# A change to a kernel

A Trainium2 kernel in Tile. Each change is traced through the code before it is run; then its result is given, and at the end why.

## The inputs

From the reference program:

~~~python
D_MODEL = 1024
BATCH = 1
SEQ = 1024
DEPTH = 1
N_ATT_HEADS = 4
ATT_DK = 64
ATT_DV = 2 * ATT_DK
ATT_QK_W = N_ATT_HEADS * 2 * ATT_DK
ATT_V_W = N_ATT_HEADS * ATT_DV
Q_BLOCK = 128
CHUNK = 128
SGU_GROUPS = 4
SGU_GROUP_DIM = 128
SGU_W = SGU_GROUPS * SGU_GROUP_DIM
IN_W = 2 * ATT_QK_W + ATT_V_W + 2 * SGU_W
BRANCH_W = ATT_V_W + SGU_W
N_EXPERTS = 16
CAP_FACTOR = 2
D_FF_EXPERT = 2048
EPS = 1e-6
kernel_name = "hybrid_diffattn_sgu_ec_moe_encoder"
_drawn_inputs = setup_inputs
def setup_inputs(seed: int = 0) -> dict:
    key = jax.random.key(seed)
    ks = jax.random.split(key, 24)
    f32 = jnp.float32
    L, D = DEPTH, D_MODEL
    nrm = lambda k, shape, scale: jax.random.normal(k, shape, f32) * scale
    return {
        "x": jax.random.normal(ks[0], (BATCH, SEQ, D), f32),
        "norm_mix_g": 1.0 + nrm(ks[1], (L, D), 0.02),
        "w_in": nrm(ks[2], (L, D, IN_W), D ** -0.5),
        "w_gate": nrm(ks[3], (L, D, 2 * D), D ** -0.5),
        "b_gate": nrm(ks[4], (L, 2 * D), 0.02),
        "lam_q1": nrm(ks[5], (L, ATT_DK), 0.1),
        "lam_k1": nrm(ks[6], (L, ATT_DK), 0.1),
        "lam_q2": nrm(ks[7], (L, ATT_DK), 0.1),
        "lam_k2": nrm(ks[8], (L, ATT_DK), 0.1),
        "subln_g": 1.0 + nrm(ks[9], (L, ATT_DV), 0.02),
        "sgu_ln_g": 1.0 + nrm(ks[10], (L, SGU_W), 0.02),
        "sgu_ln_b": nrm(ks[11], (L, SGU_W), 0.02),
        "sgu_w": nrm(ks[12], (L, SGU_GROUPS, CHUNK, CHUNK), CHUNK ** -0.5),
        "sgu_b": 1.0 + nrm(ks[13], (L, SGU_GROUPS, CHUNK), 0.02),
        "w_branch": nrm(ks[14], (L, BRANCH_W, D), (BRANCH_W // 2) ** -0.5),
        "w_out": nrm(ks[15], (L, D, D), D ** -0.5),
        "norm_ffn_g": 1.0 + nrm(ks[16], (L, D), 0.02),
        "w_router": nrm(ks[17], (L, D, N_EXPERTS), D ** -0.5),
        "w_e_gate": nrm(ks[18], (L, N_EXPERTS, D, D_FF_EXPERT), D ** -0.5),
        "w_e_up": nrm(ks[19], (L, N_EXPERTS, D, D_FF_EXPERT), D ** -0.5),
        "w_e_down": nrm(ks[20], (L, N_EXPERTS, D_FF_EXPERT, D), D_FF_EXPERT ** -0.5),
        "final_norm_g": 1.0 + nrm(ks[21], (D,), 0.02),
    }
def setup_inputs(seed=0):
    import zlib
    import numpy as np
    out = dict(_drawn_inputs(seed))
    spreads = {}
    factors = {'b_gate': 8.0,
     'lam_q1': 8.0,
     'lam_k2': 3.091,
     'subln_g': 5.011,
     'sgu_ln_g': 6.726,
     'sgu_ln_b': 7.367,
     'sgu_b': 7.644,
     'norm_ffn_g': 4.49,
     'final_norm_g': 2.749}
    for name, (base, spread) in spreads.items():
        noise = np.random.default_rng([zlib.crc32(name.encode()), seed]).standard_normal(out[name].shape)
        drawn = base * np.exp(spread * noise) if base else spread * noise
        out[name] = __import__('jax').numpy.asarray(drawn.astype(out[name].dtype))
    for name, factor in factors.items():
        out[name] = (out[name] * factor).astype(out[name].dtype)
    return out
~~~

## The kernel

This version passes the check below. Parts that the changes do not touch are left out, as marked.

~~~python
import math
from contextlib import ExitStack
import concourse.bass as bass
import concourse.tile as tile
from concourse import mybir
from concourse._compat import with_exitstack
F32 = mybir.dt.float32
F32R = mybir.dt.float32r
BF = mybir.dt.bfloat16
I32 = mybir.dt.int32
AF = mybir.ActivationFunctionType
OP = mybir.AluOpType
AX = mybir.AxisListType
S, D = 1024, 1024
H = 4
E, CAP = 16, 128
EPS = 1e-6
LAMBDA_INIT = 0.2
NSLOT = 32
NEXTRA = 16
POOLC = 768
GSA = (2,) * 10 + (3,) * 3 + (4,) * 3
MSA, ROOM, ROOM0, PF0, PF1, SA0 = 3, 36, 43, 9, 15, 1
WOS = (0, 0, 0, 0, 0, 1, 2, 3)
FY = 4
BGN, BG7, T1, T2, T3 = 4, 3, 2, 2, 4
LAG = 2
FILL = (5, 2, 1, 1) + (1, 0, 1, 0) * 7 + (1, 1, 1, 1, 1)
PU, PS_, PG, PV, PQK, PBS, PBA, PO = 0, 4, 8, 24, 28, 36, 40, 44
NPRE = 52
def slope(h):
    return 2.0 ** (-8.0 * (h + 1) / H)
def f32(ap):
    return ap.bitcast(F32)
@with_exitstack
def block_kernel(ctx, tc, x, wpre, wexp, cols, rows, sguw, out):
    nc = tc.nc
    ctx.enter_context(tc.manual_schedule())
    cst = ctx.enter_context(tc.tile_pool(name="cst", bufs=1))
    big = ctx.enter_context(tc.tile_pool(name="big", bufs=1))
    sml = ctx.enter_context(tc.tile_pool(name="sml", bufs=2))
    pre = ExitStack()
    prp = pre.enter_context(tc.tile_pool(name="prp", bufs=1))
    ext = ExitStack()
    extra = {"pool": ext.enter_context(tc.tile_pool(name="ext0", bufs=1))}
    psp = ctx.enter_context(tc.tile_pool(name="psp", bufs=1, space=bass.MemoryType.PSUM))
    drm = ctx.enter_context(tc.tile_pool(name="drm", bufs=1, space=bass.MemoryType.DRAM))
    def slot(shape, dt, name):
        return big.tile(shape, dt, name=name, tag="s", bufs=NSLOT)
    def slot2(shape, dt, name):
        return extra["pool"].tile(shape, dt, name=name, tag="s2", bufs=NEXTRA)
    def slot3(shape, dt, name):
        return extra["mid"].tile(shape, dt, name=name, tag="s3", bufs=8)
    def pbig(name, shape=(128, 1024)):
        return psp.tile(list(shape), F32, name=name, tag="P", bufs=3)
    def psml(name, shape=(128, 512)):
        return psp.tile(list(shape), F32, name=name, tag="t", bufs=2)
    mm = nc.tensor.matmul
    raw, hi, lo = {}, {}, {}
    state = {"load": 0, "split": 0, "live2": 0}
    where = {0: False, 1: False}
    NPIECE = NPRE + E * 48
    order, place = [], {}
    for j in range(E * 4 + 1):
        if j < E * 4:
            place["gu", j] = NPRE + len(order)
            order += [j * 12 + k for k in range(8)]
        if j > 0:
            place["down", j - 1] = NPRE + len(order)
            order += [(j - 1) * 12 + 8 + k for k in range(4)]
    def load(i):
        in2 = i >= NPRE and state["live2"] < NEXTRA
        state["live2"] += in2
        where[i] = in2
        t = (slot2 if in2 else slot3 if PBS < i < PBA else slot)([128, 1024], F32, "raw")
        src = wpre[i] if i < NPRE else wexp[order[i - NPRE]]
        nc.sync.dma_start(t, src)
        raw[i] = t
    def split(i):
        new = slot3 if PBS < i < PBA else slot
        h = new([128, 1024], F32R, "whi")
        l = new([128, 1024], F32R, "wlo")
        r = raw.pop(i)
        nc.scalar.activation(h, r, AF.Copy)
        nc.vector.tensor_sub(l, r, f32(h))
        hi[i], lo[i] = h, l
        state["live2"] -= where.pop(i)
    def advance(i, sa, ra, end=NPIECE):
        while state["load"] <= min(i + ra, end - 1):
            load(state["load"])
            state["load"] += 1
        while state["split"] <= min(i + sa, end - 1):
            split(state["split"])
            state["split"] += 1
    def stream(i, sa, room):
        while state["split"] <= min(i + sa, NPIECE - 1):
            if state["load"] == state["split"]:
                load(state["load"])
                state["load"] += 1
            split(state["split"])
            state["split"] += 1
        while state["load"] < NPIECE and state["load"] - state["split"] + 2 * (state["split"] - i) < room:
            load(state["load"])
            state["load"] += 1
    def take(i):
        return hi.pop(i), lo.pop(i)
    colt = cst.tile([128, 41 + 128], F32, name="colt")
    nc.gpsimd.dma_start(colt, cols)
    g_mix, b_gate, g_sub, g_ffn = colt[:, 0:8], colt[:, 8:24], colt[:, 24:25], colt[:, 25:33]
    g_fin = colt[:, 161:169]
    w_r = colt[:, 33:161].rearrange("p (k e) -> p k e", k=8)
    ramp = prp.tile([128, 128], F32, name="ramp")
    nc.gpsimd.iota(ramp, pattern=[[1, 128]], base=0, channel_multiplier=-1,
                   allow_small_or_imprecise_dtypes=True)
    ident = cst.tile([128, 128], F32, name="ident")
    nc.vector.tensor_scalar(ident, ramp, 0.0, None, op0=OP.is_equal)
    tri = cst.tile([128, 128], BF, name="tri")
    nc.vector.tensor_scalar(tri, ramp, 0.0, None, op0=OP.is_ge)
    ones_b = cst.tile([128, 128], BF, name="ones_b")
    nc.vector.memset(ones_b, 1.0)
    ones_f = cst.tile([128, 1], F32, name="ones_f")
    nc.vector.memset(ones_f, 1.0)
    slots_f = cst.tile([128, 128], F32, name="slots_f")
    nc.gpsimd.iota(slots_f, pattern=[[1, 128]], base=1, channel_multiplier=0,
                   allow_small_or_imprecise_dtypes=True)
    tabs = prp.tile([128, 1920], F32, name="tabs")
    nc.gpsimd.iota(tabs, pattern=[[1, 1920]], base=-896, channel_multiplier=-1,
                   allow_small_or_imprecise_dtypes=True)
    stat = cst.tile([128, 8, 8], F32, name="stat")
    acc_d = drm.tile([S, D], F32, name="acc_d")
    h2_d = drm.tile([S, D], F32, name="h2_d")
    gate_d = drm.tile([16, 128, 1024], F32, name="gate_d")
    stk_d = drm.tile([12, 128, 1024], F32R, name="stk_d")
    def bcast_row(t, lo_, n):
        nc.gpsimd.dma_start(t, bass.AP(tensor=rows.tensor, offset=rows.offset + lo_, ap=[[0, 128], [1, n]]))
    def rstd_of(dst, ssq, n, eng=None):
        nc.vector.tensor_scalar(dst, ssq, 1.0 / n, EPS, op0=OP.mult, op1=OP.add)
        nc.vector.reciprocal(dst, dst)
        nc.scalar.activation(dst, dst, AF.Sqrt)
    xt = []
    for t in range(8):
        v = slot([128, 1024], F32, "x")
        nc.sync.dma_start(v, x[t * 128:(t + 1) * 128, :])
        xt.append(v)
        if t == 3:
            load(0)
            load(1)
            state["load"] = 2
    hT = [(slot2([128, 1024], F32R, "hTh"), slot2([128, 1024], F32R, "hTl")) for _ in range(8)]
    def norm_x(n):
        for t in range(4 * n, 4 * n + 4):
            j = slot([128, 1024], F32, "junk")
            nc.scalar.activation(j, xt[t], AF.Square, accum_out=stat[:, 0, t:t + 1])
            rstd_of(stat[:, 1, t:t + 1], stat[:, 0, t:t + 1], D)
            nc.vector.tensor_scalar(xt[t], xt[t], stat[:, 1, t:t + 1], None, op0=OP.mult)
    def turn_x(n, k):
        p = psml("pT")
        for j in range(4):
            nc.tensor.transpose(p[:, j * 128:(j + 1) * 128], xt[4 * n + j][:, k * 128:(k + 1) * 128], ident)
        h_, l_ = hT[k][0][:, n * 512:(n + 1) * 512], hT[k][1][:, n * 512:(n + 1) * 512]
        nc.scalar.activation(h_, p, AF.Copy, scale=g_mix[:, k:k + 1])
        nc.vector.scalar_tensor_tensor(l_, p, g_mix[:, k:k + 1], f32(h_), op0=OP.mult, op1=OP.subtract)
    def gemm_k(p, w, n, k):
        ks, ns = slice(k * 128, (k + 1) * 128), slice(n * 512, (n + 1) * 512)
        (wh, wl), (rhh, rhl) = w, hT[k]
        mm(p[:, ns], wh[:, ks], rhh[:, ns], start=(k == 0), stop=False)
        mm(p[:, ns], wh[:, ks], rhl[:, ns], start=False, stop=False)
        mm(p[:, ns], wl[:, ks], rhh[:, ns], start=False, stop=(k == 7))
    def gemm_t(p, w):
        (wh, wl) = w
        for k in range(8):
            ks = slice(k * 128, (k + 1) * 128)
            rhh, rhl = hT[k]
            for a, b, first, last in ((wh, rhh, k == 0, False), (wh, rhl, False, False),
                                      (wl, rhh, False, k == 7)):
                for n in range(2):
                    mm(p[:, n * 512:(n + 1) * 512], a[:, ks], b[:, n * 512:(n + 1) * 512], start=first, stop=last)
    def gemm_n(p, lhs, ws):
        for k in range(8):
            lh, ll = lhs(k)
            wh, wl = ws[k // 2]
            wh, wl = wh[:, (k % 2) * 512:(k % 2 + 1) * 512], wl[:, (k % 2) * 512:(k % 2 + 1) * 512]
            mm(p, lh, wh, start=(k == 0), stop=False)
            mm(p, lh, wl, start=False, stop=False)
            mm(p, ll, wh, start=False, stop=(k == 7))
    norm_x(0)
    advance(PU, 0, 1)
    uT = []
    def u_out(p):
        u = slot([128, 1024], F32, "uT")
        nc.scalar.activation(u, p, AF.Gelu)
        uT.append(u)
    pu0, pu1 = pbig("pu"), pbig("pu")
    w0 = take(PU)
    for k in range(8):
        turn_x(0, k)
# ... lines 197 to 200 left out
    gemm_k(pu0, w0, 0, 7)
    w1 = take(PU + 1)
    norm_x(1)
    for k in range(8):
# ... lines 205 to 217 left out
    swt = slot([128, 4, 128], F32, "swt")
    nc.gpsimd.dma_start(swt, sguw)
    xt = w0 = w1 = None
    for b in range(2, 4):
        advance(PU + b, b - 1, b + 2)
        p = pbig("pu")
        gemm_t(p, take(PU + b))
        if b == 2:
            u_out(pu0)
# ... lines 227 to 229 left out
    def col_tok(t):
        return lambda k: (hT[k][0][:, t * 128:(t + 1) * 128], hT[k][1][:, t * 128:(t + 1) * 128])
    advance(PS_, 3, 5)
    ws = [take(PS_ + j) for j in range(4)]
    sn = []
    for t in range(8):
        p = psml("psn") if t % 2 else pbig("psn", (128, 512))
        v = slot([128, 512], F32, "sn")
        gemm_n(p, col_tok(t), ws)
        nc.scalar.activation(v, p, AF.Gelu, accum_out=stat[:, 2, t:t + 1])
        nc.vector.tensor_scalar(stat[:, 3, t:t + 1], stat[:, 2, t:t + 1], -1.0 / 512, None, op0=OP.mult)
        nc.vector.tensor_scalar(v, v, stat[:, 3, t:t + 1], None, op0=OP.add)
        jk = slot([128, 512], F32, "junk")
        nc.scalar.activation(jk, v, AF.Square, accum_out=stat[:, 4, t:t + 1])
        sn.append(v)
        if t >= 4:
            advance(PG, min(t - 4, 2), 4)
    ws = None
    rstd_of(stat[:, 5, :], stat[:, 4, :], 512)
    def norm_s(t):
        nc.vector.scalar_tensor_tensor(sn[t], sn[t], stat[:, 5, t:t + 1], lng[:, 0], op0=OP.mult, op1=OP.mult)
        nc.vector.tensor_add(sn[t], sn[t], lng[:, 1])
    lam = cst.tile([128, 4], F32, name="lam")
    lj = prp.tile([128, 64], F32, name="lj")
    for j in range(2):
        o = 512 + 128 * j
        nc.vector.scalar_tensor_tensor(lj, sgub[:, o:o + 64], 1.0, sgub[:, o + 64:o + 128], op0=OP.mult,
                                       op1=OP.mult, accum_out=lam[:, j:j + 1])
    def gate_block(b):
        advance(PG + b, GSA[b], GSA[b] + 3)
        p = pbig("pg")
        gemm_t(p, take(PG + b))
        g = slot([128, 1024], F32, "gst")
        nc.scalar.activation(g, p, AF.Sigmoid, bias=b_gate[:, b:b + 1])
        nc.gpsimd.dma_start(gate_d[b], g)
    bT = uT
    def spatial(g):
        p = pbig("pz")
        for c in range(8):
            mm(p[:, c * 128:(c + 1) * 128], sn[c][:, g * 128:(g + 1) * 128], swt[:, g, :], start=True, stop=True)
        z = slot([128, 8, 128], F32, "z")
        nc.vector.tensor_tensor(z, p.rearrange("p (c t) -> p c t", c=8),
                                sgub[:, None, g * 128:(g + 1) * 128].to_broadcast([128, 8, 128]), op=OP.add)
        nc.vector.tensor_mul(uT[g], uT[g], z.rearrange("p c t -> p (c t)"))
    for b in range(16):
# ... lines 275 to 278 left out
        if b == 2:
            nc.scalar.activation(tabs, tabs, AF.Abs)
            nc.scalar.activation(tabs, tabs, AF.Copy, scale=-1.0)
        if 2 <= b < 6:
            spatial(b - 2)
    sn = None
    nc.scalar.activation(lam[:, 0:2], lam[:, 0:2], AF.Exp)
    nc.vector.tensor_sub(lam[:, 2:3], lam[:, 1:2], lam[:, 0:1])
    nc.vector.tensor_scalar(lam[:, 2:3], lam[:, 2:3], -LAMBDA_INIT, None, op0=OP.add)
    advance(PV, 3, 6)
    ws = [take(PV + j) for j in range(4)]
    vv = [(slot([128, 8, 128], F32R, "vh"), slot([128, 8, 128], F32R, "vl")) for _ in range(H)]
    for tp in range(4):
        if tp:
            advance(PQK - 1, 1 if tp < 3 else 2, 4, PBS)
        p = pbig("pv")
        for j in range(2):
            gemm_n(p[:, j * 512:(j + 1) * 512], col_tok(2 * tp + j), ws)
        pr = p.rearrange("p (a h d) -> p a h d", a=2, h=H)
        for h, (vh, vl) in enumerate(vv):
            nc.scalar.activation(vh[:, 2 * tp:2 * tp + 2], pr[:, :, h], AF.Copy)
            nc.vector.tensor_sub(vl[:, 2 * tp:2 * tp + 2], pr[:, :, h], f32(vh[:, 2 * tp:2 * tp + 2]))
    ws = None
    bhl = []
    def split_b(g):
        bh, bl = slot([128, 1024], F32R, "bh"), slot([128, 1024], F32R, "bl")
        nc.scalar.activation(bh, bT[g], AF.Copy)
        nc.vector.tensor_sub(bl, bT[g], f32(bh))
        bT[g] = None
        bhl.append((bh, bl))
    stk = {}
    for pos, h in enumerate(reversed(range(H))):
        st = [slot([128, 1024], F32R, f"st{j}") for j in range(4)]
        for j, sc in enumerate((0.125 / slope(h), 1.0)):
            advance(PQK + 2 * pos + j, 1, 3, PBS + 1)
            p = pbig("pqk")
            gemm_t(p, take(PQK + 2 * pos + j))
            hi_, lo_ = st[2 * j], st[2 * j + 1]
            nc.scalar.activation(hi_, p, AF.Copy, scale=sc)
            nc.vector.scalar_tensor_tensor(lo_, p, sc, f32(hi_), op0=OP.mult, op1=OP.subtract)
# ... lines 319 to 328 left out
    attp = extra["mid"] = att.enter_context(tc.tile_pool(name="attp", bufs=1))
    oT = []
    steps = [(h, qt) for h in range(H) for qt in range(8)]
    PR, AA, AT, ZZ = {}, {}, {}, {}
    ssq = cst.tile([128, 32], F32, name="ssq")
    zall = cst.tile([128, 2, 32], F32, name="zall")
# ... lines 335 to 348 left out
    def biasmax(i, c):
        h, qt = steps[i]
        if c == 0:
            ZZ[i] = sml.tile([128, 8], F32, name="zz", bufs=4)
        s = slot([128, 1024], F32, "sc")
        nc.vector.tensor_tensor_reduce(s, PR[i][c], tabs[:, 896 - qt * 128:1920 - qt * 128], -slope(h), 3.0e38,
                                       op0=OP.add, op1=OP.min, accum_out=ZZ[i][:, c:c + 1])
        PR[i][c] = s
    def expo(i, c):
        s = PR[i][c]
        nc.scalar.activation(s, s, AF.Exp, bias=ZZ[i][:, c:c + 1], scale=-1.0, accum_out=zall[:, c, i:i + 1])
    def factor(i):
        zz = ZZ[i]
        nc.vector.reciprocal(zz[:, 2:3], zall[:, 1, i:i + 1])
        nc.vector.scalar_tensor_tensor(zz[:, 3:4], zz[:, 2:3], zall[:, 0, i:i + 1], lam[:, 2:3], op0=OP.mult,
                                       op1=OP.mult)
    def weight(i):
        zz = ZZ.pop(i)
        p0, p1 = PR.pop(i)
        a, b = slice(0, POOLC), slice(POOLC, 1024)
        nc.gpsimd.tensor_tensor(p1[:, a], p1[:, a], zz[:, 3:4].to_broadcast([128, POOLC]), op=OP.mult)
        nc.gpsimd.tensor_tensor(p0[:, a], p0[:, a], p1[:, a], op=OP.add)
        nc.vector.scalar_tensor_tensor(p0[:, b], p1[:, b], zz[:, 3:4], p0[:, b], op0=OP.mult, op1=OP.add)
        AA[i] = p0
    def turn(i):
        a = AA[i]
        p = pbig("pA", (128, 8, 128))
        for k in range(8):
            nc.tensor.transpose(p[:, k, :], a[:, k * 128:(k + 1) * 128], ident)
        AA[i] = p
    def a_hi(i):
        qt = steps[i][1]
        if qt % 2 == 0:
            AT[0] = attp.tile([128, 8, 256], F32R, name="aTh", bufs=2)
            AT[1] = attp.tile([128, 8, 256], F32R, name="aTl", bufs=2)
        q2 = (qt % 2) * 128
        nc.scalar.activation(AT[0][:, :, q2:q2 + 128], AA[i], AF.Copy)
    def a_lo(i):
        h, qt = steps[i]
        q2 = (qt % 2) * 128
        nc.vector.tensor_sub(AT[1][:, :, q2:q2 + 128], AA.pop(i), f32(AT[0][:, :, q2:q2 + 128]))
        if qt % 2 == 1:
            for part in range(2):
                todo.append((h, qt // 2, AT[0], AT[1], part))
    todo = []
    OA = {}
# ... lines 395 to 412 left out
    def gate_in(b):
        g = (slot3 if mids[0] else slot)([128, 1024], F32, "gin")
        nc.sync.dma_start(g, gate_d[b])
        return g
    late = []
    mids = [True]
    def flush():
        while late:
            f, *args = late.pop(0)
            f(*args)
    def finish(m, ns, p, dt):
        nc.vector.tensor_mul(m[:, ns], m[:, ns], p)
        if ns.stop == 1024:
            (nc.sync if dt < 6 else nc.gpsimd).dma_start(gate_d[8 + dt], m)
# ... lines 427 to 445 left out
    g_sub8 = cst.tile([128, 1], F32, name="g_sub8")
    nc.vector.tensor_scalar(g_sub8, g_sub, 1.0 - LAMBDA_INIT, None, op0=OP.mult)
    zinv = cst.tile([128, 32], F32, name="zinv")
    ahl = []
    def squares(h):
        sq = slot([128, 1024], F32, "sq")
        nc.scalar.activation(sq, oT[h], AF.Square)
        return sq
    def sumsq(hs, sqs):
        p = pbig("pq", (128, 32))
        for h, sq in zip(hs, sqs):
            for j in range(8):
                mm(p[:, h * 8 + j:h * 8 + j + 1], sq[:, j * 128:(j + 1) * 128], ones_f, start=True,
                   stop=True)
        c = slice(8 * hs[0], 8 * hs[-1] + 8)
        nc.vector.reciprocal(zinv[:, c], zall[:, 0, c])
        nc.vector.tensor_tensor(ssq[:, c], p[:, c], zinv[:, c], op=OP.mult)
        nc.vector.tensor_mul(ssq[:, c], ssq[:, c], zinv[:, c])
        rstd_of(ssq[:, c], ssq[:, c], 128)
        nc.vector.tensor_mul(ssq[:, c], ssq[:, c], zinv[:, c])
# ... lines 466 to 482 left out
    SQ = {}
# ... lines 484 to 498 left out
        for _ in range(FILL[i + 1] if i >= 0 else 0):
# ... lines 500 to 521 left out
    for _ in range(4):
# ... lines 523 to 525 left out
    for _ in fill:
# ... lines 527 to 533 left out
    extra["pool"] = moe.enter_context(tc.tile_pool(name="ext1", bufs=1))
    srp = moe.enter_context(tc.tile_pool(name="srp", bufs=1))
    mT = [(slot2([128, 8, 128], F32R, "mh"), slot2([128, 8, 128], F32R, "ml")) for _ in range(8)]
    state["live2"] = 16
    def branch_a(p, w, dt, ks):
        for k in ks:
            o = (dt % 2) * 512 + k * 128
            for c, (x_, y_) in enumerate(((0, 0), (0, 1), (1, 0))):
                for n in range(2):
                    ns = slice(n * 512, n * 512 + 512)
                    mm(p[:, ns], w[x_][:, o:o + 128], ahl[k][y_][:, ns], start=(k == 0 and c == 0),
                       stop=(k == 3 and c == 2))
    P, W, G = {}, {}, {}
    def mix(d):
        ga, gb = G[d]
        nc.vector.tensor_mul(ga, ga, P.pop(d))
        (nc.gpsimd if d < 6 else nc.vector).tensor_tensor(ga, ga, gb, op=OP.add)
    def spread(d):
        ga, gb = G.pop(d)
        for t, (mh, ml) in enumerate(mT):
            nc.scalar.activation(mh[:, d, :], ga[:, t * 128:(t + 1) * 128], AF.Copy)
            nc.vector.tensor_sub(ml[:, d, :], ga[:, t * 128:(t + 1) * 128], f32(mh[:, d, :]))
# ... lines 556 to 559 left out
        P[dt] = pbig("pya")
# ... lines 561 to 582 left out
    P = W = None
# ... lines 584 to 586 left out
    wr = cst.tile([128, 8, 16], F32, name="wr")
# ... lines 588 to 590 left out
    def prefetch(n):
        for _ in range(n):
            load(state["load"])
            state["load"] += 1
    aux = cst.tile([128, 8, 16, 5], BF, name="aux")
    tmp = srp.tile([128, 8, 16], F32, name="auxt")
# ... lines 597 to 600 left out
    affw = srp.tile([128, 8, 32], F32, name="affw")
    nc.vector.memset(affw, 0.0)
    aff = affw[:, :, 0:16]
    theta = cst.tile([16, 1], F32, name="theta")
    sgn = cst.tile([64, 1], F32, name="sgn")
    nc.vector.memset(sgn, -1.0)
    nc.vector.memset(sgn[0:32], 1.0)
    def sort_steps(t, n):
# ... lines 609 to 611 left out
        cur = srp.tile([64, 128], F32, name="row", bufs=2)
        nc.vector.tensor_scalar(cur[:rows_], pt[:rows_], sgn[:rows_] if t == 0 else -1.0, None, op0=OP.mult)
        yield
        dst = srp.tile([64, 128], F32, name="srt", bufs=3)
        for r in range(16):
            yield
            nc.vector.max(dst[:rows_, 8 * r:8 * r + 8], cur[:rows_])
            if r < 15:
                yield
                nx = srp.tile([64, 128], F32, name="srw", bufs=4)
# ... lines 622 to 625 left out
    def merge_steps(t):
        o = SRT.pop(t)
        if t % 2 and t < 6:
            v = srp.tile([16, 128], F32, name="bit", bufs=4)
# ... lines 630 to 632 left out
        m = srp.tile([16, 128], F32, name="bit", bufs=4)
        nc.vector.scalar_tensor_tensor(m, o, -1.0, TOP[0], op0=OP.mult, op1=OP.max)
        d = 64 if t < 7 else 0
        while d:
            nx = srp.tile([16, 128], F32, name="bit", bufs=4)
# ... lines 638 to 641 left out
            yield
            nc.vector.tensor_tensor(b[:, :, 1], a[:, :, 0], a[:, :, 1], op=OP.min)
            m = nx
            d //= 2
        TOP[0] = m
    SRT, TOP, SG, MG = {}, [None], [], []
    merged = [0]
    def start_sort(t, n):
        g = sort_steps(t, n)
        next(g)
        SG.append(g)
    turn_of = [0]
    def bg(n):
        for _ in range(n):
            if TOP[0] is None and 0 in SRT:
                TOP[0] = SRT.pop(0)
            if not MG and merged[0] + 1 in SRT and TOP[0] is not None:
                merged[0] += 1
                MG.append(merge_steps(merged[0]))
            gens = [(SG, g) for g in SG] + [(MG, g) for g in MG]
            if not gens:
                return
            turn_of[0] += 1
            of, g = gens[turn_of[0] % len(gens)]
            if next(g, gens) is gens:
                of.remove(g)
    X2, RT = {}, {}
    def load_x(t):
        xr = slot([128, 1024], F32, "xr")
        nc.sync.dma_start(xr, x[t * 128:(t + 1) * 128, :])
        X2[t] = xr
    def out_k(p, t, k, n0, nn):
        mh, ml = mT[t]
        wh, wl = wo[k]
        for a, b, f, l in ((mh, wh, k == 0, False), (mh, wl, False, False), (ml, wh, False, k == 7)):
            for n in range(nn):
                mm(p[:, n * 512:(n + 1) * 512], a[:, k, :], b[:, (n0 + n) * 512:(n0 + n + 1) * 512],
                   start=f, stop=l)
    def route_a(t, h0=0, nh=2):
        xr = X2[t]
        cs = slice(h0 * 512, (h0 + nh) * 512)
        if h0 == 0:
            RT[t] = (slot([128, 8, 128], F32, "xT"), slot([128, 1024], F32, "h2"),
                     sml.tile([128, 8], F32, name="rs", bufs=3))
        xT, h2, rs = RT[t]
        pt = pbig("pxT", (128, 4 * nh, 128))
        for k in range(4 * nh):
            nc.tensor.transpose(pt[:, k, :], xr[:, h0 * 512 + k * 128:h0 * 512 + (k + 1) * 128], ident)
        if nh == 1:
            nc.scalar.activation(xT[:, 4 * h0:4 * h0 + 4], pt, AF.Copy)
        nc.scalar.activation(h2[:, cs], xr[:, cs], AF.Square, accum_out=rs[:, 6 * h0:6 * h0 + 1])
        if nh == 2:
            nc.scalar.activation(xT, pt, AF.Copy)
        if h0 == 1:
            nc.vector.tensor_add(rs[:, 0:1], rs[:, 0:1], rs[:, 6:7])
        if h0 + nh == 2:
            rstd_of(rs[:, 1:2], rs[:, 0:1], D)
            nc.gpsimd.tensor_tensor(h2, xr, rs[:, 1:2].to_broadcast([128, 1024]), op=OP.mult)
            nc.gpsimd.tensor_tensor(h2, h2, gfb, op=OP.mult)
            nc.gpsimd.dma_start(h2_d[t * 128:t * 128 + 128, :], h2)
    PL = {}
    def logits(t, ks):
        xT = RT[t][0]
        if ks[0] == 0:
            PL[t] = psml("pl", (128, 16))
        for k in ks:
            mm(PL[t], xT[:, k, :], wr[:, k, :], start=(k == 0), stop=(k == 7))
    def route_b(t, n=0):
        rs = RT.pop(t)[2]
        pl = PL.pop(t)
        nc.vector.tensor_reduce(rs[:, 2:3], pl, axis=AX.X, op=OP.max)
        nc.vector.scalar_tensor_tensor(rs[:, 3:4], rs[:, 2:3], -1.0, rs[:, 1:2], op0=OP.mult, op1=OP.mult)
        nc.scalar.activation(aff[:, t, :], pl, AF.Exp, bias=rs[:, 3:4], scale=rs[:, 1:2], accum_out=rs[:, 4:5])
        bg(n)
        nc.vector.reciprocal(rs[:, 5:6], rs[:, 4:5])
        nc.vector.tensor_scalar(aff[:, t, :], aff[:, t, :], rs[:, 5:6], None, op0=OP.mult)
    def store_x(t):
        nc.gpsimd.dma_start(acc_d[t * 128:t * 128 + 128, :], X2[t])
    load_x(0)
    prefetch(PF0)
    for t in range(7):
        load_x(t + 1)
        p = pbig("po")
        for k in range(8):
            if k == 7 and t in (2, 4, 6):
                start_sort(t - 2, 2)
            if k == 2 and t > 0:
                route_a(t - 1)
            if k == 5 and t > 0:
                logits(t - 1, range(8))
                route_b(t - 1, 4)
# ... lines 733 to 735 left out
        store_x(t)
        state["live2"] -= 2
        prefetch(2)
    P = [pbig("po", (128, 512)) for _ in range(2)]
# ... lines 740 to 763 left out
    start_sort(7, 1)
    while SG or MG or merged[0] < 7:
        bg(1)
    nc.vector.tensor_reduce(theta, TOP[0], axis=AX.X, op=OP.min)
    mT = wo = None
    state["live2"] -= 2
    prefetch(PF1)
    pth = psml("pth", (128, 16))
    nc.tensor.transpose(pth, theta.to_broadcast([16, 128]), ident[:16, :16])
    thbb = pth[:, None, :].to_broadcast([128, 8, 16])
    gt = cst.tile([128, 8, 16], BF, name="gt")
    eq = cst.tile([128, 8, 16], BF, name="eq")
    nc.vector.tensor_tensor(gt, aff, thbb, op=OP.is_gt)
    nc.vector.tensor_tensor(eq, aff, thbb, op=OP.is_equal)
    def prefix(p, m, last, first=True):
        mm(p, tri, m, start=first, stop=False)
        for t in range(1, 8):
            mm(p[:, t:, :], ones_b, m[:, t - 1:t, :].to_broadcast([128, 8 - t, 16]), start=False,
               stop=last and t == 7)
    pg = psml("pc2", (128, 8, 16))
    prefix(pg, gt, True)
    pc = psml("pc", (128, 8, 16))
    for t in range(8):
        mm(pc, ones_b, gt[:, t:t + 1, :].to_broadcast([128, 8, 16]), start=(t == 0), stop=False)
    prefix(pc, eq, True, False)
    nc.vector.tensor_copy(aux[:, :, :, 2], aff)
    nc.vector.tensor_tensor(tmp, aff, aux[:, :, :, 2], op=OP.subtract)
    nc.vector.tensor_copy(aux[:, :, :, 3], tmp)
    nc.vector.tensor_tensor(aux[:, :, :, 4], tmp, aux[:, :, :, 3], op=OP.subtract)
    slotm = cst.tile([128, 8, 16], F32, name="slotm")
    sel = srp.tile([128, 8, 16], F32, name="sel")
    nc.vector.tensor_tensor(slotm, pg, gt, op=OP.mult)
    nc.vector.scalar_tensor_tensor(sel, pc, float(CAP), eq, op0=OP.is_le, op1=OP.mult)
    nc.vector.tensor_tensor(sel, pc, sel, op=OP.mult)
    nc.vector.tensor_add(slotm, slotm, sel)
    IDX, GV, XS, XT, HT, GU = {}, {}, {}, {}, {}, {}
    OH = {}
    def prep(e):
        oh = OH[e] = slot([128, 8, 128], BF, "oh")
        nc.vector.tensor_tensor(oh, slots_f[:, None, :].to_broadcast([128, 8, 128]),
                                slotm[:, :, e:e + 1].to_broadcast([128, 8, 128]), op=OP.is_equal)
    def gather(e):
        oh = OH.pop(e)
        pa = psml("pa", (128, 8))
        for t in range(8):
            mm(pa[:, 0:5], oh[:, t, :], aux[:, t, e, :], start=(t == 0), stop=(t == 7))
        ax = sml.tile([128, 8], F32, name="ax", bufs=3)
        nc.vector.tensor_copy(ax[:, 0:5], pa[:, 0:5])
        idx = sml.tile([128, 1], I32, name="idx", bufs=3)
        nc.vector.scalar_tensor_tensor(idx, ax[:, 0:1], 128.0, ax[:, 1:2], op0=OP.mult, op1=OP.add)
        nc.vector.tensor_add(ax[:, 5:6], ax[:, 2:3], ax[:, 3:4])
        nc.vector.tensor_add(ax[:, 6:7], ax[:, 5:6], ax[:, 4:5])
        xs = slot([128, 1024], F32, "xs")
        nc.gpsimd.indirect_dma_start(out=xs, out_offset=None, in_=h2_d[:, :],
                                     in_offset=bass.IndirectOffsetOnAxis(ap=idx[:, :1], axis=0))
        IDX[e], GV[e], XS[e] = idx, ax[:, 6:7], xs
    def xst(e, parts=(0, 1)):
        if parts[0] == 0:
            XT[e] = slot([128, 8, 128], F32R, "xh"), slot([128, 8, 128], F32R, "xl")
        xh, xl = XT[e]
        for j in parts:
            pt = psml("pxs", (128, 4, 128))
            for k in range(4):
                nc.tensor.transpose(pt[:, k, :], XS[e][:, (4 * j + k) * 128:(4 * j + k + 1) * 128], ident)
            js = slice(4 * j, 4 * j + 4)
            nc.scalar.activation(xh[:, js], pt, AF.Copy)
            nc.vector.tensor_sub(xl[:, js], pt, f32(xh[:, js]))
        if parts[-1] == 1:
            XS.pop(e)
    def gu(e, q, hooks):
        xh, xl = XT[e]
        p = pbig("pgu")
        base = place["gu", e * 4 + q]
        for k in range(8):
            if k in hooks:
                hooks[k]()
            stream(base + k, MSA, ROOM)
            wh, wl = take(base + k)
            for a, b, f, l in ((xh, wh, k == 0, False), (xh, wl, False, False), (xl, wh, False, k == 7)):
                for n in range(2):
                    mm(p[:, n * 512:(n + 1) * 512], a[:, k, :], b[:, n * 512:(n + 1) * 512], start=f, stop=l)
        hh = slot([128, 2, 512], F32, "hh")
        nc.scalar.activation(hh[:, 0], p[:, 0:512], AF.Silu)
        nc.vector.tensor_mul(hh[:, 1], hh[:, 0], p[:, 512:1024])
        HT[e, q] = hh
    Y = {}
    def turn_h(e, q):
        hh = HT[e, q]
        pt = psml("pht", (128, 4, 128))
        for f in range(4):
            nc.tensor.transpose(pt[:, f, :], hh[:, 1, f * 128:(f + 1) * 128], ident)
        ht = slot([128, 2, 4, 128], F32R, "ht")
        nc.scalar.activation(ht[:, 0], pt, AF.Copy)
        nc.vector.tensor_sub(ht[:, 1], pt, f32(ht[:, 0]))
        HT[e, q] = ht
    def down(e, q):
        ht = HT.pop((e, q))
        if q == 0:
            Y[e] = pbig("py")
        p = Y[e]
        base = place["down", e * 4 + q]
        for f in range(4):
            stream(base + f, MSA, ROOM)
            wh, wl = take(base + f)
            st, en = q == 0 and f == 0, q == 3 and f == 3
            for a, b, s_, l in ((0, wh, st, False), (0, wl, False, False), (1, wh, False, en)):
                for n in range(2):
                    mm(p[:, n * 512:(n + 1) * 512], ht[:, a, f, :], b[:, n * 512:(n + 1) * 512],
                       start=s_, stop=l)
        if q == 3 and e < E - 1:
            y = slot([128, 1024], F32, "y")
            nc.scalar.activation(y, p, AF.Copy, scale=GV[e])
            nc.gpsimd.indirect_dma_start(out=acc_d[:, :], out_offset=bass.IndirectOffsetOnAxis(
                ap=IDX[e][:, :1], axis=0), in_=y, in_offset=None, compute_op=OP.add)
            Y.pop(e)
    LAST = []
    def own_rows():
        e = E - 1
        y = slot([128, 1024], F32, "y")
        nc.vector.scalar_tensor_tensor(y, Y[e], GV[e], LAST[0], op0=OP.mult, op1=OP.add)
        j = slot([128, 1024], F32, "fj")
        rs = sml.tile([128, 8], F32, name="rs", bufs=3)
        nc.scalar.activation(j, y, AF.Square, accum_out=rs[:, 0:1])
        yield
        rstd_of(rs[:, 1:2], rs[:, 0:1], D)
        nc.vector.scalar_tensor_tensor(j, y, rs[:, 1:2], LAST[1], op0=OP.mult, op1=OP.mult)
        yield
        nc.gpsimd.indirect_dma_start(out=out[:, :], out_offset=bass.IndirectOffsetOnAxis(
            ap=IDX[e][:, :1], axis=0), in_=j, in_offset=None)
    def finals_in():
        gn = slot2([128, 1024], F32, "gn")
        p = pbig("pgn")
        for k in range(8):
            nc.tensor.transpose(p[:, k * 128:(k + 1) * 128], g_fin[:, k:k + 1].to_broadcast([128, 128]), ident)
        nc.scalar.activation(gn, p, AF.Copy)
        own = slot2([128, 1024], F32, "own")
        nc.gpsimd.indirect_dma_start(out=own, out_offset=None, in_=acc_d[:, :],
                                     in_offset=bass.IndirectOffsetOnAxis(ap=IDX[E - 1][:, :1], axis=0))
        LAST.extend((own, gn))
        for t in range(8):
            v = slot2([128, 1024], F32, "fx")
            nc.sync.dma_start(v, acc_d[t * 128:(t + 1) * 128, :])
            LAST.append(v)
    rsf = cst.tile([128, 2, 8], F32, name="rsf")
    def final_sum(t):
        j = slot([128, 1024], F32, "fj")
        nc.scalar.activation(j, LAST[2 + t], AF.Square, accum_out=rsf[:, 0, t:t + 1])
    def final_out(t):
        fx, gn = LAST[2 + t], LAST[1]
        c = slice(t, t + 1)
        rstd_of(rsf[:, 1, c], rsf[:, 0, c], D)
        nc.vector.scalar_tensor_tensor(fx, fx, rsf[:, 1, c], gn, op0=OP.mult, op1=OP.mult)
        nc.sync.dma_start(out[t * 128:(t + 1) * 128, :], fx)
    prep(0)
    gather(0)
    stream(NPRE, SA0, ROOM0)
    xst(0)
    prev = None
    for e in range(E):
        for q in range(4):
            hooks = {}
            if prev:
                hooks[4] = lambda p=prev: turn_h(*p)
            if e + 1 < E:
                hooks.update({0: {1: lambda: prep(e + 1), 6: lambda: gather(e + 1)},
                              2: {6: lambda: xst(e + 1, (0,))},
                              3: {2: lambda: xst(e + 1, (1,))}}.get(q, {}))
            elif q == 3:
                hooks[0] = finals_in
            gu(e, q, hooks)
            if (e, q) == (E - 1, 3):
                stream(NPIECE - 8, 8, ROOM)
            if prev:
                down(*prev)
            prev = (e, q)
    turn_h(*prev)
    final_sum(0)
    for t in range(FY):
        final_sum(t + 1)
        final_out(t)
    down(*prev)
    own = own_rows()
    next(own)
    for t in range(FY, 8):
        if t < 7:
            final_sum(t + 1)
        final_out(t)
        if t >= 6:
            next(own, None)
    moe.close()
def _pack(inputs):
    import numpy as np
    a = {k: np.asarray(v) for k, v in inputs.items()}
    w_in, w_gate, w_br, w_out = a["w_in"][0], a["w_gate"][0], a["w_branch"][0], a["w_out"][0]
    def cols(w):
        return [b.reshape(8, 128, 128).transpose(1, 0, 2).reshape(128, 1024)
                for b in np.split(w, w.shape[1] // 128, axis=1)]
    def wide(w):
        return [w[256 * j:256 * j + 256].reshape(2, 128, 512).transpose(1, 0, 2).reshape(128, 1024)
                for j in range(4)]
    def branch(w):
        v = w.reshape(4, 128, 4, 2, 128).transpose(2, 1, 3, 0, 4)
        return [v[j].reshape(128, 1024) for j in range(4)]
    q, k, v, u, s = (w_in[:, 512 * j:512 * j + 512] for j in range(5))
    qk = [m for pair in list(zip(cols(q), cols(k)))[::-1] for m in pair]
    pre = cols(u) + wide(s) + cols(w_gate) + wide(v) + qk + branch(w_br[512:]) + branch(w_br[:512]) \
        + [w_out[128 * j:128 * j + 128] for j in range(8)]
    wpre = np.stack(pre)
    ex = np.empty((E, 4, 12, 128, 1024), w_out.dtype)
    gate, up, down = a["w_e_gate"][0], a["w_e_up"][0], a["w_e_down"][0]
    ex[:, :, :8, :, :512] = gate.reshape(E, 8, 128, 4, 512).transpose(0, 3, 1, 2, 4)
    ex[:, :, :8, :, 512:] = up.reshape(E, 8, 128, 4, 512).transpose(0, 3, 1, 2, 4)
    ex[:, :, 8:] = down.reshape(E, 4, 4, 128, 1024)
    colv = np.concatenate([a["norm_mix_g"][0].reshape(8, 128).T, a["b_gate"][0].reshape(16, 128).T,
                           a["subln_g"][0].reshape(1, 128).T, a["norm_ffn_g"][0].reshape(8, 128).T,
                           a["w_router"][0].reshape(8, 128, 16).transpose(1, 0, 2).reshape(128, 128),
                           a["final_norm_g"].reshape(8, 128).T], axis=1)
    rowv = np.concatenate([a["sgu_ln_g"][0], a["sgu_ln_b"][0], a["sgu_b"][0].reshape(-1),
                           a["lam_q1"][0], a["lam_k1"][0], a["lam_q2"][0], a["lam_k2"][0],
                           a["norm_ffn_g"][0]])
    sguw = a["sgu_w"][0].transpose(2, 0, 1)
    return [("x", a["x"][0]), ("wpre", wpre), ("wexp", ex.reshape(E * 48, 128, 1024)), ("cols", colv),
            ("rows", rowv), ("sguw", sguw)]
def kernel(**inputs):
    import numpy as _np
    import concourse.bacc as _bacc
    from concourse.bass_utils import run_bass_kernel_spmd as _run
    nc = _bacc.Bacc("TRN2", target_bir_lowering=False, num_devices=1)
    arrays, args = {}, []
    for name, a in _pack(inputs):
        a = _np.ascontiguousarray(a)
        arrays[name] = a
        args.append(nc.dram_tensor(name, a.shape, mybir.dt.from_np(a.dtype), kind="ExternalInput").ap())
    args.append(nc.dram_tensor("out_0", (S, D), F32, kind="ExternalOutput").ap())
# ... lines 998 to 1002 left out
~~~

## The check

Each version is built for the chip and then run in the instruction-level simulator with its race detector on. The run must end, and the outputs must be finite and agree with the reference within bounds. A version can fail by a data race, a semaphore race, a deadlock, NaN or inf, wrong values, a read of memory that it has not written, or a refusal by the build. The simulator fills memory that was never written with NaN and refuses most reads of bytes that still belong to an earlier tile. Tile gives a tile its slot at its first write; tiles of one tag take their slots in the order in which the code first writes them, while other ready work may be reordered; a deadlock over slots is found when the kernel is built.

## Change 1, to the kernel above

~~~diff
--- before.py
+++ after.py
@@ -22,9 +22,9 @@
 GSA = (2,) * 10 + (3,) * 3 + (4,) * 3
 MSA, ROOM, ROOM0, PF0, PF1, SA0 = 3, 36, 43, 9, 15, 1
 WOS = (0, 0, 0, 0, 0, 1, 2, 3)
-FY = 4
 BGN, BG7, T1, T2, T3 = 4, 3, 2, 2, 4
 LAG = 2
+LEAD = 5
 FILL = (5, 2, 1, 1) + (1, 0, 1, 0) * 7 + (1, 1, 1, 1, 1)
 PU, PS_, PG, PV, PQK, PBS, PBA, PO = 0, 4, 8, 24, 28, 36, 40, 44
 NPRE = 52
@@ -93,6 +93,7 @@
             split(state["split"])
             state["split"] += 1
     def stream(i, sa, room):
+        sa += max(0, min(LEAD, (i - (NPIECE - 112)) // 16))
         while state["split"] <= min(i + sa, NPIECE - 1):
             if state["load"] == state["split"]:
                 load(state["load"])
@@ -859,61 +860,93 @@
     def down(e, q):
         ht = HT.pop((e, q))
         if q == 0:
-            Y[e] = pbig("py")
-        p = Y[e]
+            Y[e] = pbig("py") if e < E - 1 else [pbig("py", (128, 512)) for _ in range(2)]
         base = place["down", e * 4 + q]
-        for f in range(4):
-            stream(base + f, MSA, ROOM)
-            wh, wl = take(base + f)
-            st, en = q == 0 and f == 0, q == 3 and f == 3
-            for a, b, s_, l in ((0, wh, st, False), (0, wl, False, False), (1, wh, False, en)):
-                for n in range(2):
-                    mm(p[:, n * 512:(n + 1) * 512], ht[:, a, f, :], b[:, n * 512:(n + 1) * 512],
-                       start=s_, stop=l)
+        parts = ((0, 0), (0, 1), (1, 0))
+        if (e, q) != (E - 1, 3):
+            for f in range(4):
+                stream(base + f, MSA, ROOM)
+                w = take(base + f)
+                for c, (a, b) in enumerate(parts):
+                    for n in range(2):
+                        p = Y[e][:, n * 512:(n + 1) * 512] if e < E - 1 else Y[e][n]
+                        mm(p, ht[:, a, f, :], w[b][:, n * 512:(n + 1) * 512],
+                           start=q == 0 and f == 0 and c == 0, stop=q == 3 and f == 3 and c == 2)
+                if e == E - 1:
+                    next(FIN, None)
+        else:
+            ws = [take(base + f) for f in range(4)]
+            for n in range(2):
+                for f in range(4):
+                    for c, (a, b) in enumerate(parts):
+                        mm(Y[e][n], ht[:, a, f, :], ws[f][b][:, n * 512:(n + 1) * 512], start=False,
+                           stop=f == 3 and c == 2)
         if q == 3 and e < E - 1:
             y = slot([128, 1024], F32, "y")
-            nc.scalar.activation(y, p, AF.Copy, scale=GV[e])
+            nc.scalar.activation(y, Y.pop(e), AF.Copy, scale=GV[e])
             nc.gpsimd.indirect_dma_start(out=acc_d[:, :], out_offset=bass.IndirectOffsetOnAxis(
                 ap=IDX[e][:, :1], axis=0), in_=y, in_offset=None, compute_op=OP.add)
-            Y.pop(e)
-    LAST = []
+    LAST = {}
+    rsf = cst.tile([128, 2, 8], F32, name="rsf")
+    def finals():
+        while state["load"] < NPIECE or state["live2"] >= NEXTRA - 1:
+            yield
+        gn = LAST["gn"] = slot2([128, 1024], F32, "gn")
+        for n in range(2):
+            p = psml("pgn")
+            for k in range(4):
+                nc.tensor.transpose(p[:, k * 128:(k + 1) * 128],
+                                    g_fin[:, 4 * n + k:4 * n + k + 1].to_broadcast([128, 128]), ident)
+            nc.scalar.activation(gn[:, n * 512:(n + 1) * 512], p, AF.Copy)
+        p = None
+        own = LAST["own"] = slot2([128, 1024], F32, "own")
+        nc.gpsimd.indirect_dma_start(out=own, out_offset=None, in_=acc_d[:, :],
+                                     in_offset=bass.IndirectOffsetOnAxis(ap=IDX[E - 1][:, :1], axis=0))
+        state["live2"] += 2
+        j = slot([128, 1024], F32, "fj")
+        fx, age = LAST["fx"], []
+        yield
+        done = 0
+        while done < 8:
+            if len(fx) < 8 and state["live2"] < NEXTRA:
+                t = len(fx)
+                fx.append(slot2([128, 1024], F32, "fx"))
+                nc.sync.dma_start(fx[t], acc_d[t * 128:(t + 1) * 128, :])
+                state["live2"] += 1
+                age.append(0)
+            for t in range(len(age)):
+                age[t] += 1
+            if done < len(fx) and age[done] > 3:
+                nc.scalar.activation(j, fx[done], AF.Square, accum_out=rsf[:, 0, done:done + 1])
+                done += 1
+                LAST["squared"] = done
+            yield
+    def roots():
+        c = slice(LAST["rooted"], LAST["squared"])
+        LAST["rooted"] = c.stop
+        rstd_of(rsf[:, 1, c], rsf[:, 0, c], D)
+    def final_out():
+        t = LAST["out"]
+        if t < LAST["rooted"]:
+            LAST["out"] = t + 1
+            fx = LAST["fx"][t]
+            nc.vector.scalar_tensor_tensor(fx, fx, rsf[:, 1, t:t + 1], LAST["gn"], op0=OP.mult, op1=OP.mult)
+            nc.sync.dma_start(out[t * 128:(t + 1) * 128, :], fx)
     def own_rows():
         e = E - 1
-        y = slot([128, 1024], F32, "y")
-        nc.vector.scalar_tensor_tensor(y, Y[e], GV[e], LAST[0], op0=OP.mult, op1=OP.add)
-        j = slot([128, 1024], F32, "fj")
+        y, j = slot([128, 1024], F32, "y"), slot([128, 1024], F32, "fj")
         rs = sml.tile([128, 8], F32, name="rs", bufs=3)
-        nc.scalar.activation(j, y, AF.Square, accum_out=rs[:, 0:1])
-        yield
+        for n in range(2):
+            ns = slice(n * 512, n * 512 + 512)
+            nc.vector.scalar_tensor_tensor(y[:, ns], Y[e][n], GV[e], LAST["own"][:, ns], op0=OP.mult, op1=OP.add)
+            nc.scalar.activation(j[:, ns], y[:, ns], AF.Square, accum_out=rs[:, 5 * n:5 * n + 1])
+        nc.vector.tensor_add(rs[:, 0:1], rs[:, 0:1], rs[:, 5:6])
         rstd_of(rs[:, 1:2], rs[:, 0:1], D)
-        nc.vector.scalar_tensor_tensor(j, y, rs[:, 1:2], LAST[1], op0=OP.mult, op1=OP.mult)
-        yield
+        nc.vector.scalar_tensor_tensor(j, y, rs[:, 1:2], LAST["gn"], op0=OP.mult, op1=OP.mult)
         nc.gpsimd.indirect_dma_start(out=out[:, :], out_offset=bass.IndirectOffsetOnAxis(
             ap=IDX[e][:, :1], axis=0), in_=j, in_offset=None)
-    def finals_in():
-        gn = slot2([128, 1024], F32, "gn")
-        p = pbig("pgn")
-        for k in range(8):
-            nc.tensor.transpose(p[:, k * 128:(k + 1) * 128], g_fin[:, k:k + 1].to_broadcast([128, 128]), ident)
-        nc.scalar.activation(gn, p, AF.Copy)
-        own = slot2([128, 1024], F32, "own")
-        nc.gpsimd.indirect_dma_start(out=own, out_offset=None, in_=acc_d[:, :],
-                                     in_offset=bass.IndirectOffsetOnAxis(ap=IDX[E - 1][:, :1], axis=0))
-        LAST.extend((own, gn))
-        for t in range(8):
-            v = slot2([128, 1024], F32, "fx")
-            nc.sync.dma_start(v, acc_d[t * 128:(t + 1) * 128, :])
-            LAST.append(v)
-    rsf = cst.tile([128, 2, 8], F32, name="rsf")
-    def final_sum(t):
-        j = slot([128, 1024], F32, "fj")
-        nc.scalar.activation(j, LAST[2 + t], AF.Square, accum_out=rsf[:, 0, t:t + 1])
-    def final_out(t):
-        fx, gn = LAST[2 + t], LAST[1]
-        c = slice(t, t + 1)
-        rstd_of(rsf[:, 1, c], rsf[:, 0, c], D)
-        nc.vector.scalar_tensor_tensor(fx, fx, rsf[:, 1, c], gn, op0=OP.mult, op1=OP.mult)
-        nc.sync.dma_start(out[t * 128:(t + 1) * 128, :], fx)
+    LAST.update(fx=[], squared=0, rooted=0, out=0)
+    FIN = finals()
     prep(0)
     gather(0)
     stream(NPRE, SA0, ROOM0)
@@ -928,28 +961,31 @@
                 hooks.update({0: {1: lambda: prep(e + 1), 6: lambda: gather(e + 1)},
                               2: {6: lambda: xst(e + 1, (0,))},
                               3: {2: lambda: xst(e + 1, (1,))}}.get(q, {}))
-            elif q == 3:
-                hooks[0] = finals_in
+            elif q:
+                for k in range(8):
+                    def hook(k=k, p=prev):
+                        if k == 4:
+                            turn_h(*p)
+                        next(FIN, None)
+                        if q == 3:
+                            roots() if k == 1 else final_out() if k > 2 else None
+                    hooks[k] = hook
             gu(e, q, hooks)
             if (e, q) == (E - 1, 3):
+                roots()
                 stream(NPIECE - 8, 8, ROOM)
             if prev:
                 down(*prev)
             prev = (e, q)
     turn_h(*prev)
-    final_sum(0)
-    for t in range(FY):
-        final_sum(t + 1)
-        final_out(t)
+    while LAST["out"] < 8:
+        if LAST["out"] == LAST["rooted"]:
+            while LAST["squared"] == LAST["rooted"]:
+                next(FIN)
+            roots()
+        final_out()
     down(*prev)
-    own = own_rows()
-    next(own)
-    for t in range(FY, 8):
-        if t < 7:
-            final_sum(t + 1)
-        final_out(t)
-        if t >= 6:
-            next(own, None)
+    own_rows()
     moe.close()
 def _pack(inputs):
     import numpy as np
~~~

### Trace

1. The hunks, in order.
- Constants: `FY` goes, `LEAD = 5` comes.
- `stream`: `sa` grows by up to 5 near the end; touches tags "s" (32 slots) and "s2" (16).
- `down`: expert 15 accumulates in two `pbig("py", (128, 512))` tiles, tag "P" (3 slots); `next(FIN, None)` after each f; (15,3) runs n-major.
- `finals`, `roots`, `final_out`, `own_rows`: generator for `gn`, `own`, `fx` (tag "s2"), `pgn` on tag "t", one junk `j`, `rsf`, `acc_d`, `out`.
- Main loop: hooks for e = 15, q = 1..3; `roots()` after `gu(15,3)`.
- Tail: all `final_out`, then `down(15,3)`, `own_rows`.

2. Piece places. `NPIECE` = 52 + 768 = 820. Gu j sits at 60 + 12(j-1) for j ≥ 1, down j-1 follows it. So gu 59 = 756, gu 60 = 768..775, down 59 = 776..779, gu 61 = 780..787, down 60 = 788..791, gu 62 = 792, down 61 = 800, gu 63 = 804..811, down 62 = 812..815, down 63 = 816..819. The extra lead `(i - 708) // 16` is 1 from i = 724, 4 from 772, 5 from 788; negative values clamp to 0.

3. Are reads of `acc_d` traced after expert 14's scatter-add? That scatter is in `down(14,3)`, after `gu(15,0)`. The hooks need `elif q:` with e = 15, so the first `next(FIN)` is at gu(15,1), k = 0; in `down` it needs `e == E - 1`. Every read of `acc_d` follows the last accumulate in the trace, and Tile tracks the pool tile `acc_d` for read-after-write. Closed by `elif q:`.

4. When does `finals` start? Loading is done when piece 819 passes `load - split + 2*(split - i) < 36`, that is 819 + split - 2i < 36. With split = i + sa + 1: 820 + sa - i < 36. At i = 787, sa = 7: 40, no. With sa = 8: i > 792, so i = 793 (gu(15,2), k = 1). Hooks run before `stream`, so the first pass is at k = 2 at the earliest. After `stream(793)` split = 802, raws 802..819 number 18, of which at most 16 are in "s2". The guard wants `live2` ≤ 14. Each stream splits one more; after i = 797, split = 806 and 14 raws remain, so the start is no later than hook k = 6 of gu(15,2), provided `live2` counts only raws (16 set, 8 × 2 taken off in the printed lines).

5. Does "s2" overflow? `gn`, `own` add 2 under guard ≤ 14, each `fx` needs `live2 < NEXTRA`. A raw's slot frees at its `split`, which is traced before the allocation that the count permits. Final occupancy is gn + own + 8 fx = 10 ≤ 16. The load waiting for a slot waits only on an earlier traced split.

6. Is `roots()` ever given an empty slice? Take the latest start, hook k = 6 of gu(15,2) (call A, up to the first `yield`). Then k = 7: fx0 if `live2` < 16; after A `live2` ≤ 16, `stream(798)` splits one, 13 raws + 2 = 15, so fx0 is made, age 1. `down(15,1)` gives four calls: ages 2, 3, 4 (square, `squared` = 1), then fx1 is squared on the next. Gu(15,3) k = 0 and k = 1 bring `squared` to 4 if each call added an fx, which holds since one raw is split per step. So `roots()` at k = 1 sees slice 0:4, or more with an earlier start.

7. The second `roots()`, after `gu(15,3)`. The earliest start is hook k = 2 of gu(15,2). Then fx0 at k = 3, square 1 at k = 6, 2 at k = 7, 3..6 in `down(15,1)`, 7 at k = 0 and 8 at k = 1 of gu(15,3): `rooted` = 8 and the second call would get slice 8:8. Is that start reachable? It needs at most 14 of the 18 raws in "s2". `load` sends a raw to "s2" whenever `live2 < 16`, and in `stream` splits precede loads. In steady state raws number 36 - 2(sa+1): 28 at sa = 3, 18 at sa = 8, always above 16, so `live2` returns to 16 after each stream that loads. At i = 793 one split, one load (819): `live2` = 16 afterwards. It must fall by 2, at most one per stream: after 794 and 795 at best, so the start is k = 4 at the earliest. Then fx0 at k = 5 at best, square 1 at down f = 0, 4 at f = 3, 6 at k = 1 of gu(15,3). So `rooted` is 4 to 6, and by k = 7 six more calls finish the 8 squares. The second slice is non-empty. With 16 of 18 raws in "s2", two are in "s", so the start lies in k = 4..6; a split of an "s" raw may delay an fx by one call, which still leaves `squared` ≥ 1 at k = 1.

8. `final_out` reads `rsf[:, 1, t]` only for `t < rooted`, written by `rstd_of` from columns that the Square's `accum_out` wrote. The tail loop emits the rest; `next(FIN)` without default is reached only if squared equals rooted below 8, when the generator is alive.

9. Does tag "P" deadlock? `down(14,3)` holds Y14 with pgu(15,0) read out. `down(15,0)` first writes Y[0], Y[1]: Y14 is released by its copy, pgu(15,0) is released, pgu(15,1) is released after Silu and `tensor_mul`, all traced earlier. From then two slots are held and gu(15,2), gu(15,3) take the third in turn; pgu's release needs only its matmuls and the two readers. `pgn` moved to tag "t", which removes the fourth claimant. Hooks inside gu put `pgn` transposes in other banks, evacuated by ScalarE at once. No cycle forms.

10. Accumulation groups. `start` is set at q = 0, f = 0, c = 0 for each n, each in its own tile and bank of 512 fp32; The Trainium skill, PSUM — Partial Sum Buffer, states the first-matmul flag clears bits only in its own bank. `parts` reproduces (hi,wh), (hi,wl), (lo,wh) with `w = (hi, lo)`. `own_rows` reads bank 0 while TensorE writes the other tile's bank.

11. Tag "s" pressure. Streamed use is raws in "s" plus 2(sa+1): at sa = 8, 18 + 2 = 20, the same 36 - 16 as before; the load condition bounds it while raws ≥ 16, and 18 ≥ 16 holds. After loading ends use is ≤ 18 plus the raws still in "s" and the held `j`. Others: xh, xl, hh, ht, y, about 6. `stream(812, 8)` splits through 819, so all four `take` calls of (15,3) find pieces. The total stays under 32.

12. `own_rows`: rs columns 0 and 5 are written by the two Squares, summed, then `rstd_of`. One PSUM tensor input per VectorE instruction. `GV[15]` lives in `ax`, with no later allocation. The scatter to `out` is traced after all eight plain stores; whether the builder orders writes to the external `out` is not printed, but the scatter's access pattern is all of `out[:, :]` and overlaps each store as a write-after-write, which Tile's per-instruction hook records.

13. Forecast. No certain fault was found. The riskiest points are the scatter over rows of `out` against the stores, closed by its place after `while LAST["out"] < 8`, and the empty slice in `roots`, closed by the `live2 >= NEXTRA - 1` guard delaying the start. A slot deadlock under the manual schedule remains possible but is not shown. The version should pass.

Verdict before the run: it passes the check (chance of passing: 77 in 100).

### Result

The version passed the check. It also gave the right result on a Trainium2 chip.

## Why change 1 passed

A near version deadlocked:

~~~text
DeadlockException: Deadlock detected!
Tile pgn_16709 (needed by I-16710, InstMatmult from kernel.py::897) is waiting for a slot of tag 'P' of pool 'psp' (bufs=3); all of that tag's slots are held by pgu_16635, py_16583, py_16584.
If the tiles on a line above must be live at the same time, raise bufs= for their tag or give some of them another tag.
  line 1035, in kernel: with tile.TileContext(nc) as tc:
~~~

From that version to this one:

~~~diff
--- before.py
+++ after.py
@@ -893,8 +893,10 @@
             yield
         gn = LAST["gn"] = slot2([128, 1024], F32, "gn")
-        p = pbig("pgn")
-        for k in range(8):
-            nc.tensor.transpose(p[:, k * 128:(k + 1) * 128], g_fin[:, k:k + 1].to_broadcast([128, 128]), ident)
-        nc.scalar.activation(gn, p, AF.Copy)
+        for n in range(2):
+            p = psml("pgn")
+            for k in range(4):
+                nc.tensor.transpose(p[:, k * 128:(k + 1) * 128],
+                                    g_fin[:, 4 * n + k:4 * n + k + 1].to_broadcast([128, 128]), ident)
+            nc.scalar.activation(gn[:, n * 512:(n + 1) * 512], p, AF.Copy)
         p = None
         own = LAST["own"] = slot2([128, 1024], F32, "own")
@@ -910,5 +912,4 @@
                 t = len(fx)
                 fx.append(slot2([128, 1024], F32, "fx"))
-                print("fx",t,state)
                 nc.sync.dma_start(fx[t], acc_d[t * 128:(t + 1) * 128, :])
                 state["live2"] += 1
@@ -922,10 +923,8 @@
             yield
     def roots():
-        print("roots",LAST["squared"],state)
         c = slice(LAST["rooted"], LAST["squared"])
         LAST["rooted"] = c.stop
         rstd_of(rsf[:, 1, c], rsf[:, 0, c], D)
     def final_out():
-        print("fo",LAST["out"],LAST["rooted"],state)
         t = LAST["out"]
         if t < LAST["rooted"]:
~~~

The tightest place is tag "P", `bufs=3`. For expert 15, `down` takes `[pbig("py", (128, 512)) for _ in range(2)]`, and both tiles stay live until `own_rows`. That leaves one slot for `pgu`. `finals` first passes its guard from a hook inside gu(15,2), at a k between 2 and 6, when that `pgu` is mid-accumulation. All three slots are then held.

`p = psml("pgn")`, in two halves of 512 columns, puts the `g_fin` transposes on tag "t". Its tiles at that point, `pgn` and `pht`, are read out right after they are written.

The near version had `p = pbig("pgn")`. Its message says pgn_16709 waits for tag 'P', held by pgu_16635, py_16583 and py_16584. The `py` tiles are freed only at the end of the kernel. `pgu` needs matmuls traced after the waiting transpose, and under `tc.manual_schedule()` they keep their place behind it. The slot rule comes from the code's `bufs=3` and from the message. The build found this deadlock, so no program reached a chip.

The original kernel also had `pbig("pgn")`. There a single `Y[e] = pbig("py")` held one slot, so a third was free.

The trace in hindsight. The forecast was right. Step 9 decided it: two `py` tiles plus one `pgu` fill tag "P", and `pgn` on tag "t" removes the fourth claimant, the one the near version's message names. Step 7 is false where it says that `live2` returns to 16 after each stream that loads. Where `sa` grows, as at i = 788, `stream` splits two pieces and loads none, so `live2` can fall by two, and it climbs back only as raws held in "s" are split. Its value of 16 after i = 793 and its earliest start of k = 4 therefore do not follow. Step 11's count of two raws in "s" rests on the same error and can be higher. Steps 4, 6 and 7 took the `live2` count from printed lines, with left-out lines nearby. Step 12 rested on an unprinted point, whether the builder orders writes to `out`. The pass settles the slot deadlock left open in step 13 and the empty-slice doubt in `roots`. The race detector reported nothing for the scatter to `out`, and the chip run gave the right result.

To carry over. When a change splits a long-lived PSUM accumulator into several tiles of one tag, count the live tiles of that tag against `bufs` at every allocation traced inside an open accumulation, hooks and generators included.
